# Transformer layer with gated conformer, windowed-attention and short-convolution branches, then feed-forward

A Trainium2 kernel in Tile, and a series of changes to it. Each change is traced through the code, then its result is given.

The weights arrive as 160 chunks of eight 128 by 128 blocks; `take` hands them out in order, and `prep` loads chunk c + 2 when chunk c is first taken and splits it into a `whi` and a `wlo` tile, four buffers each. TensorE forms each product from three matmuls over these halves into PSUM tiles of tag "ps" (eight buffers), and ScalarE and VectorE evacuate them into tiles of tag "t" (62 buffers). `slot()` is called between matmul groups: it runs the functions due at that slot number, starts one attention block from `starts`, and spends a budget on the queue `conv` of depthwise-convolution taps. The three branches are gated and merged, followed by an output projection, a gated feed-forward layer and a final norm. Data dependencies order the engines, and slots are granted within a tag in the order of first writes in the code.

## The inputs

The reference program's inputs, by name, type and shape:

~~~text
x: float32 [1, 512, 1024]
norm1_g: float32 [1, 1024]
w_in: float32 [1, 1024, 9216]
conf_dw_w: float32 [1, 31, 768]
conf_dw_b: float32 [1, 768]
conf_ln_g: float32 [1, 768]
conf_ln_b: float32 [1, 768]
w_conf_out: float32 [1, 768, 1024]
sc_dw_w: float32 [1, 3, 768]
w_sc_out: float32 [1, 768, 1024]
w_attn_out: float32 [1, 256, 1024]
w_o: float32 [1, 1024, 1024]
norm2_g: float32 [1, 1024]
w_up: float32 [1, 1024, 5632]
ffn_dw_w: float32 [1, 3, 5632]
w_down: float32 [1, 2816, 1024]
final_g: float32 [1024]
~~~

## The kernel

This version passes the check below.

~~~python
from collections import deque
from contextlib import ExitStack
import numpy as np
import concourse.bass as bass
import concourse.tile as tile
from concourse import mybir
from concourse._compat import with_exitstack
F32 = mybir.dt.float32
F32R = mybir.dt.float32r
AF = mybir.ActivationFunctionType
ALU = mybir.AluOpType
AX = mybir.AxisListType
P = 128
D = 1024
S = 512
KD = D // P
HEADS = 4
HD = 64
CONF = 768
KC = CONF // P
CONF_K = 31
DFF = 2816
KF = DFF // P
EPS = 1e-6
NEG = -1e30
N_HEADS_ALL = 12
UNIT = 8
N_UNITS = 1280
WARM = 10
GAP = 1
BUSY, FREE = 1.9, 3.0
G1, G2 = 0, 8
CW = 16
CB = CW + KC * CONF_K
LG = CB + KC
LB = LG + KC
SW = LB + KC
FW = SW + KC * 3
NPAR = FW + 2 * KF * 3
BRANCHES = (("w_sc_out", 2, KC), ("w_attn_out", 0, 2), ("w_conf_out", 1, KC))
def weight_units():
    aw = CONF // P
    a0, g0 = 18, 18 + aw
    b0, c0, x0 = 30, 36, 42
    gate0 = 48
    u = []
    for j in range(KC):
        for k in range(KD):
            u += [("w_in", k, a0 + j), ("w_in", k, g0 + j)]
    for g in range(3):
        for m in (0, 6):
            for p in range(2):
                u += [("w_in", k, m + 2 * g + p) for k in range(KD)]
        if g == 0:
            for k in range(KD):
                u += [("w_in", k, 12 + p) for p in range(2)]
    for k in range(KD):
        u += [("w_in", k, 14 + p) for p in range(4)]
    for j in range(KC):
        for m in (c0, x0, b0):
            u += [("w_in", k, m + j) for k in range(KD)]
    for name, br, n in BRANCHES:
        for s in range(KD + 1):
            if s < KD:
                u += [("w_in", k, gate0 + br * KD + s) for k in range(KD)]
            if s >= 1:
                u += [(name, k, s - 1) for k in range(n)]
    for j in range(KD):
        u += [("w_o", k, j) for k in range(KD)]
    for j in range(KF):
        for m in (j, KF + j):
            u += [("w_up", k, m) for k in range(KD)]
    for k in range(KF):
        u += [("w_down", k, c) for c in range(KD)]
    assert len(u) == N_UNITS
    return u
def score_bias():
    slopes = np.exp2(-8.0 * np.arange(1, N_HEADS_ALL + 1, dtype=np.float32) / np.float32(N_HEADS_ALL)).astype(np.float32)
    i = np.arange(P)
    out = np.zeros((4, P, 512), np.float32)
    q, k = i[:, None], np.arange(256)[None, :]
    steps = q + P - k
    ok = (steps >= 0) & (steps <= 128)
    for p in range(2):
        for h in range(2):
            b = np.where(ok, -(slopes[2 * p + h] * steps.astype(np.float32)), np.float32(NEG))
            out[p, :, h * 256 : (h + 1) * 256] = b
    s1 = i[:, None] - i[None, :]
    s2 = s1 // 4
    ok1 = (s1 >= 0) & (s1 <= 128)
    ok2 = (s1 >= 0) & (s2 <= 128) & (s1 % 4 == 0)
    for p in range(2):
        for h in range(2):
            b1 = np.where(ok1, -(slopes[4 + 2 * p + h] * (s1 * 4).astype(np.float32)), np.float32(NEG))
            b2 = np.where(ok2, -(slopes[8 + 2 * p + h] * (s2 * 16).astype(np.float32)), np.float32(NEG))
            out[2 + p, :, h * 256 : h * 256 + 128] = b1
            out[2 + p, :, h * 256 + 128 : (h + 1) * 256] = b2
    return out
def selector():
    s = np.zeros((4, 256), np.float32)
    for h in range(4):
        s[h, (h // 2) * 128 + (h % 2) * 64 : (h // 2) * 128 + (h % 2) * 64 + 64] = 1.0
    return s
@with_exitstack
def trunk(ctx: ExitStack, tc: tile.TileContext, xT, wts, par, bias, sel, ident, fg, out):
    nc = tc.nc
    cp = ctx.enter_context(tc.tile_pool(name="cp", bufs=1))
    wp = ctx.enter_context(tc.tile_pool(name="wp", bufs=3))
    tp = ctx.enter_context(tc.tile_pool(name="tp", bufs=62))
    sp = ctx.enter_context(tc.tile_pool(name="sp", bufs=2))
    pp = ctx.enter_context(tc.tile_pool(name="pp", bufs=8, space=bass.MemoryType.PSUM))
    V, A, T = nc.vector, nc.scalar, nc.tensor
    def t512(dt=F32, name="t", w=512):
        return tp.tile([P, w], dt, tag="t", name=name)
    def ps512(name="ps"):
        return pp.tile([P, 512], F32, tag="ps", name=name)
    chunks = {}
    def prep(c, pieces=1, load=True, work=True):
        n = UNIT * P // pieces
        cut = [slice(i * n, (i + 1) * n) for i in range(pieces)]
        if load:
            w32 = wp.tile([P, UNIT * P], F32, tag="w32", name=f"w32_{c}", bufs=4)
            hi = wp.tile([P, UNIT * P], F32R, tag="whi", name=f"whi_{c}", bufs=WB)
            lo = wp.tile([P, UNIT * P], F32R, tag="wlo", name=f"wlo_{c}", bufs=WB)
            for s in cut:
                nc.sync.dma_start(w32[:, s], wts[c][:, s])
            chunks[c] = (hi, lo)
            w32s[c] = w32
        if work:
            hi, lo = chunks[c]
            for s in cut:
                w_split(c, s)
    w32s = {}
    def w_split(c, s):
        hi, lo = (q[:, s] for q in chunks[c])
        A.copy(hi, w32s[c][:, s])
        V.tensor_tensor(out=lo, in0=w32s[c][:, s], in1=hi.bitcast(F32), op=ALU.subtract)
    WB = 4
    AHEAD = 2
    state = {"unit": 0, "prepped": 0}
    def take(n=1):
        u = state["unit"]
        c, o = divmod(u, UNIT)
        assert o + n <= UNIT
        while state["prepped"] <= min(c + AHEAD, N_UNITS // UNIT - 1):
            prep(state["prepped"])
            state["prepped"] += 1
        state["unit"] += n
        hi, lo = chunks[c]
        return hi[:, o * P : (o + n) * P], lo[:, o * P : (o + n) * P]
    def mm3(ps, w, x, first, last):
        T.matmul(ps, w[0], x[0], start=first, stop=False)
        T.matmul(ps, w[0], x[1], start=False, stop=False)
        T.matmul(ps, w[1], x[0], start=False, stop=last)
    ones32 = cp.tile([P, P], F32, name="ones32")
    V.memset(ones32, 1.0)
    ones = cp.tile([P, P], F32R, name="ones")
    A.copy(ones, ones32)
    zero = t512(F32R, "zero")
    V.memset(zero.bitcast(F32), 0.0)
    warm = ps512("warm")
    for _ in range(WARM):
        T.matmul(warm, zero[:, :P], zero, start=True, stop=True)
    par_sb = cp.tile([P, NPAR], F32, name="par_sb")
    def pc(i):
        return par_sb[:, i : i + 1]
    xts = [t512(name=f"xT{k}") for k in range(KD)]
    def load_x(k, eng=nc.sync):
        eng.dma_start(xts[k], xT[k])
    prep(0, 2, work=False)
    load_x(0, nc.scalar)
    nc.scalar.dma_start(par_sb, par)
    load_x(1)
    load_x(2)
    load_x(3)
    prep(1, 1, work=False)
    for k in range(4, KD):
        load_x(k)
    state["prepped"] = 2
    ident_sb = cp.tile([P, P], F32, name="ident_sb")
    nc.sync.dma_start(ident_sb, ident)
    sel32 = cp.tile([4, 256], F32, name="sel32")
    nc.sync.dma_start(sel32, sel)
    sel_sb = cp.tile([4, 256], F32R, name="sel_sb")
    def split(src, name, hi_scale=None):
        hi = t512(F32R, name + "h")
        lo = t512(F32R, name + "l")
        if hi_scale is None:
            A.copy(hi, src)
            V.tensor_tensor(out=lo, in0=src, in1=hi.bitcast(F32), op=ALU.subtract)
        else:
            A.activation(hi, src, AF.Copy, scale=hi_scale)
            V.scalar_tensor_tensor(out=lo, in0=src, scalar=hi_scale, in1=hi.bitcast(F32), op0=ALU.mult, op1=ALU.subtract)
        return hi, lo
    def tt(out, a, b, op):
        V.tensor_tensor(out=out, in0=a, in1=b, op=op)
    def sumup(parts, name):
        acc = t512(name=name + "acc")
        tt(acc, parts[0], parts[1], ALU.add)
        for q in parts[2:]:
            tt(acc, acc, q, ALU.add)
        return split(acc, name + "s")
    def colsum(hi, lo, name):
        ps = ps512(name + "ps")
        T.matmul(ps, ones, hi, start=True, stop=False)
        T.matmul(ps, ones, lo, start=False, stop=True)
        return ps
    def rsqrt_of(ps, n, name):
        a = t512(name=name + "a")
        V.tensor_scalar(out=a, in0=ps, scalar1=1.0 / n, scalar2=EPS, op0=ALU.mult, op1=ALU.add)
        y = t512(name=name + "y")
        A.activation(y, a, AF.Sqrt)
        r = t512(name=name + "r")
        V.reciprocal(out=r, in_=y)
        A.activation(y, r, AF.Square)
        V.scalar_tensor_tensor(out=y, in0=y, scalar=-0.5, in1=a, op0=ALU.mult, op1=ALU.mult)
        V.scalar_tensor_tensor(out=r, in0=y, scalar=1.5, in1=r, op0=ALU.add, op1=ALU.mult)
        return r
    class Queue:
        def __init__(self):
            self.q = deque()
        def add(self, fn, cost=0.7):
            self.q.append((cost, fn))
        credit = 0.0
        def run(self, budget):
            self.credit += budget
            while self.q and self.credit > 0:
                cost, fn = self.q.popleft()
                fn()
                self.credit -= cost
        def drain(self):
            self.run(1e9)
    due = {}
    now = [0]
    starts = deque()
    def later(n, fn):
        due.setdefault(now[0] + n, []).append(fn)
    def slot():
        now[0] += 1
        for fn in due.pop(now[0], ()):
            fn()
        if starts:
            starts.popleft()()
        conv.run(BUSY if due else FREE)
    xg = []
    for k in range(KD):
        w_split(k // 4, slice(k % 4 * 256, (k % 4 + 1) * 256))
        xg.append(split(xts[k], f"xg{k}", pc(G1 + k)))
    A.copy(sel_sb, sel32)
    box = {}
    def squares():
        sq = []
        for k in range(KD):
            q = t512(name=f"sq{k}")
            A.activation(q, xts[k], AF.Square)
            sq.append(q)
        return sumup(sq, "n1")
    def hn_of(k):
        def fn():
            y = t512(name=f"hy{k}")
            V.scalar_tensor_tensor(out=y, in0=xts[k], scalar=pc(G1 + k), in1=box["r1"], op0=ALU.mult, op1=ALU.mult)
            hn[k] = split(y, f"hn{k}")
        return fn
    hn = [None] * KD
    conv = Queue()
    apad = []
    cacc = [None] * KC
    def conf_in(j):
        pa, pg = ps512(f"pa{j}"), ps512(f"pg{j}")
        for k in range(KD):
            wa, wg = take(), take()
            mm3(pa, wa, xg[k], k == 0, k == KD - 1)
            mm3(pg, wg, xg[k], k == 0, k == KD - 1)
        return pa, pg
    def conf_gate(j, pa, pg):
        r1 = box["r1"]
        g = t512(name=f"cg{j}")
        tt(g, pg, r1, ALU.mult)
        A.activation(g, g, AF.Sigmoid)
        a = t512(name=f"ca{j}", w=512 + CONF_K - 1)
        V.memset(a[:, : CONF_K - 1], 0.0)
        av = a[:, CONF_K - 1 :]
        tt(av, pa, r1, ALU.mult)
        tt(av, av, g, ALU.mult)
        apad.append(a)
    def conv_tasks(j):
        def first():
            cacc[j] = t512(name=f"cc{j}")
            V.tensor_scalar(out=cacc[j], in0=apad[j][:, 0:512], scalar1=pc(CW + j * CONF_K), scalar2=pc(CB + j), op0=ALU.mult, op1=ALU.add)
        def tap(t):
            return lambda: V.scalar_tensor_tensor(
                out=cacc[j], in0=apad[j][:, t : t + 512], scalar=pc(CW + j * CONF_K + t), in1=cacc[j], op0=ALU.mult, op1=ALU.add
            )
        return [first] + [tap(t) for t in range(1, CONF_K)]
    conf = [None] * KC
    def ln_tasks():
        def mean_sum():
            parts = sumup(cacc, "lm")
            later(2, lambda: mean(parts))
        def mean(parts):
            ps = colsum(*parts, "lm")
            box["mu"] = t512(name="mu")
            A.activation(box["mu"], ps, AF.Copy, scale=1.0 / CONF)
            for i in range(3):
                later(1 + i, lambda i=i: centre(i))
        def centre(i):
            for j in (2 * i, 2 * i + 1):
                tt(cacc[j], cacc[j], box["mu"], ALU.subtract)
                q = t512(name=f"lq{j}")
                A.activation(q, cacc[j], AF.Square)
                box[f"lq{j}"] = q
            if i == 2:
                later(1, var_sum)
        def var_sum():
            parts = sumup([box[f"lq{j}"] for j in range(KC)], "lv")
            later(2, lambda: var(parts))
        def var(parts):
            box["lr"] = rsqrt_of(colsum(*parts, "lv"), CONF, "lv")
            for i in range(3):
                later(1 + i, lambda i=i: done(i))
        def done(i):
            for j in (2 * i, 2 * i + 1):
                tt(cacc[j], cacc[j], box["lr"], ALU.mult)
                y = t512(name=f"cy{j}")
                A.activation(y, cacc[j], AF.Silu, scale=pc(LG + j), bias=pc(LB + j))
                conf[j] = split(y, f"cf{j}")
        conv.add(mean_sum, 5)
    def perm(ap):
        return ap.rearrange("p (i c) -> p c i", c=4)
    def qk_tile(name, permuted):
        ps = ps512(name)
        for k in range(KD):
            mm3(ps, take(), hn[k], k == 0, k == KD - 1)
        hi, lo = t512(F32R, name + "h"), t512(F32R, name + "l")
        if permuted:
            v4 = lambda t: t.rearrange("p (c i) -> p c i", c=4)
            A.copy(v4(hi), perm(ps))
            tt(v4(lo), perm(ps), v4(hi.bitcast(F32)), ALU.subtract)
        else:
            A.copy(hi, ps)
            tt(lo, ps, hi.bitcast(F32), ALU.subtract)
        return hi, lo
    vt = {}
    U = {}
    stats = {}
    def v_tiles(s, n):
        w = []
        for k in range(KD):
            w.append(take(n // P))
        for t in range(4):
            ps = ps512(f"pv{s}{t}")
            for k in range(KD):
                if s == 0:
                    xh, xl = (q[:, t * P : (t + 1) * P] for q in hn[k])
                else:
                    xh, xl = (perm(q)[:, t] for q in hn[k])
                wh, wl = w[k]
                T.matmul(ps[:, :n], xh, wh, start=k == 0, stop=False)
                T.matmul(ps[:, :n], xl, wh, start=False, stop=False)
                T.matmul(ps[:, :n], xh, wl, start=False, stop=k == KD - 1)
            hi, lo = t512(F32R, f"v{s}{t}h"), t512(F32R, f"v{s}{t}l")
            A.copy(hi[:, :n], ps[:, :n])
            tt(lo[:, :n], ps[:, :n], hi[:, :n].bitcast(F32), ALU.subtract)
            vt[s, t] = (hi, lo)
            if s or t % 2:
                slot()
    def block(s, t, p, qk, nm, l):
        n = 128 if (s == 0 and t == 0) else 256
        sc = t512(name=f"sc{s}{t}{p}")
        scv = sc[:, : 2 * n].rearrange("p (h k) -> p h k", h=2)
        bv = bias_sb[2 * s + p].rearrange("p (h k) -> p h k", h=2)[:, :, 256 - n :]
        for h in range(2):
            ps = ps512(f"psc{s}{t}{p}{h}")
            rows = slice(h * HD, (h + 1) * HD)
            qs = slice(t * P, (t + 1) * P)
            ks = slice(max(t - 1, 0) * P, (t + 1) * P) if s == 0 else qs
            for i, (q, k) in enumerate(qk):
                o = ps[:, :n] if s == 0 else ps[:, i * P : (i + 1) * P]
                qh, ql = q[p][0][rows, qs], q[p][1][rows, qs]
                kh, kl = k[p][0][rows, ks], k[p][1][rows, ks]
                T.matmul(o, qh, kh, start=True, stop=False)
                T.matmul(o, qh, kl, start=False, stop=False)
                T.matmul(o, ql, kh, start=False, stop=True)
            V.scalar_tensor_tensor(out=scv[:, h], in0=ps[:, :n], scalar=HD**-0.5, in1=bv[:, h], op0=ALU.mult, op1=ALU.add)
        c0 = t * 4 + p * 2
        V.tensor_reduce(out=nm[:, c0 : c0 + 2], in_=scv, op=ALU.max, axis=AX.X, negate=True)
        for h in range(2):
            A.activation(scv[:, h], scv[:, h], AF.Exp, bias=nm[:, c0 + h : c0 + h + 1], accum_out=l[:, c0 + h : c0 + h + 1])
        later(GAP, lambda: block_t(s, t, p, n, sc, scv))
    def block_t(s, t, p, n, sc, scv):
        pt = ps512(f"pt{s}{t}{p}")
        nb = n // P
        for h in range(2):
            for b in range(nb):
                T.transpose(pt[:, (b * 2 + h) * P : (b * 2 + h + 1) * P], scv[:, h, b * P : (b + 1) * P], ident_sb)
        w = nb * 256
        hi, lo = t512(F32R, f"pth{s}{t}{p}"), t512(F32R, f"ptl{s}{t}{p}")
        A.copy(hi[:, :w], pt[:, :w])
        tt(lo[:, :w], pt[:, :w], hi[:, :w].bitcast(F32), ALU.subtract)
        later(1, lambda: block_v(s, t, p, nb, hi, lo))
    def block_v(s, t, p, nb, hi, lo):
        po = ps512(f"po{s}{t}{p}")
        for b in range(nb):
            if s == 0:
                vv, co = vt[0, max(t - 1, 0) + b], p * P
            else:
                vv, co = vt[1, t], b * 256 + p * P
            vh, vl = (q[:, co : co + P] for q in vv)
            bs = slice(b * 256, (b + 1) * 256)
            T.matmul(po[:, :256], vh, hi[:, bs], start=b == 0, stop=False)
            T.matmul(po[:, :256], vh, lo[:, bs], start=False, stop=False)
            T.matmul(po[:, :256], vl, hi[:, bs], start=False, stop=b == nb - 1)
        for h in range(2):
            rows = slice(h * HD, (h + 1) * HD)
            if s == 0:
                A.copy(U[s, p][rows, t * P : (t + 1) * P], po[rows, h * P : (h + 1) * P])
            else:
                A.copy(perm(U[s, p][rows])[:, t], po[rows, h * P : (h + 1) * P])
        if (s, t, p) == (1, 3, 1):
            later(1, combine_rows)
    def attn_tasks(s, qk):
        nm = sp.tile([P, 16], F32, tag=f"nm{s}", name=f"nm{s}")
        l = sp.tile([P, 16], F32, tag=f"l{s}", name=f"l{s}")
        stats[s] = (nm, l)
        for p in range(2):
            U[s, p] = t512(name=f"U{s}{p}")
        for t in range(4):
            for p in range(2):
                starts.append(lambda t=t, p=p: block(s, t, p, qk, nm, l))
    oT = [None, None]
    def combine_rows():
        rows = {}
        for i, nm in enumerate(("m", "l")):
            for s in range(2):
                ps = ps512(f"st{nm}{s}")
                for t in range(4):
                    T.transpose(ps[0:4, t * P : (t + 1) * P], stats[s][i][:, t * 4 : (t + 1) * 4], ident_sb)
                r = t512(name=f"row{nm}{s}")[0:4]
                if s == 0:
                    A.copy(r, ps[0:4])
                else:
                    A.copy(perm(r), ps[0:4].rearrange("p (c i) -> p c i", c=4))
                rows[nm, s] = r
        mn = t512(name="mn")[0:4]
        tt(mn, rows["m", 0], rows["m", 1], ALU.min)
        e = {}
        den = t512(name="den")[0:4]
        for s in range(2):
            d = rows["m", s]
            tt(d, mn, d, ALU.subtract)
            A.activation(d, d, AF.Exp)
            e[s] = d
            tt(rows["l", s], rows["l", s], d, ALU.mult)
        tt(den, rows["l", 0], rows["l", 1], ALU.add)
        V.reciprocal(out=den, in_=den)
        f = {}
        for s in range(2):
            tt(e[s], e[s], den, ALU.mult)
            hi, lo = t512(F32R, f"fh{s}")[0:4], t512(F32R, f"fl{s}")[0:4]
            A.copy(hi, e[s])
            tt(lo, e[s], hi.bitcast(F32), ALU.subtract)
            f[s] = (hi, lo)
        for p in range(2):
            later(3 + p, lambda p=p: combine_out(f, p))
    def combine_out(f, p):
        if True:
            for s in range(2):
                ps = ps512(f"F{s}{p}")
                T.matmul(ps, sel_sb[:, p * P : (p + 1) * P], f[s][0], start=True, stop=False)
                T.matmul(ps, sel_sb[:, p * P : (p + 1) * P], f[s][1], start=False, stop=True)
                tt(U[s, p], ps, U[s, p], ALU.mult)
            tt(U[0, p], U[0, p], U[1, p], ALU.add)
            oT[p] = split(U[0, p], f"oT{p}")
    short = [None] * KC
    def sc_in(j):
        pt = []
        for n in "cxb":
            ps = ps512(f"p{n}{j}")
            for k in range(KD):
                mm3(ps, take(), hn[k], k == 0, k == KD - 1)
            slot()
            pt.append(ps)
            if n == "c":
                c = t512(name=f"sc_c{j}")
                A.copy(c, ps)
            elif n == "x":
                tt(c, ps, c, ALU.mult)
                y = t512(name=f"sc_y{j}")
                A.activation(y, c, AF.Copy, scale=pc(SW + 3 * j + 2))
                for t in (1, 0):
                    d = 2 - t
                    V.scalar_tensor_tensor(
                        out=y[:, d:], in0=c[:, : 512 - d], scalar=pc(SW + 3 * j + t), in1=y[:, d:], op0=ALU.mult, op1=ALU.add
                    )
            else:
                tt(y, ps, y, ALU.mult)
                short[j] = split(y, f"sh{j}")
    got = {}
    for j in range(KC):
        got[j] = conf_in(j)
        if j == 0:
            parts = squares()
            continue
        if j == 1:
            box["r1"] = rsqrt_of(colsum(*parts, "n1"), D, "n1")
        for i in (0, 1) if j == 1 else (j,):
            conf_gate(i, *got[i])
        if j < 5:
            for k in (2 * j - 2, 2 * j - 1):
                hn_of(k)()
        if j % 2 == 1:
            for a, b in zip(conv_tasks(j - 1), conv_tasks(j)):
                conv.add(a)
                conv.add(b)
        conv.run(2.1)
    ln_tasks()
    bias_sb = []
    for i in range(4):
        t = t512(name=f"bias{i}")
        nc.sync.dma_start(t, bias[i])
        bias_sb.append(t)
    def qk_pair(g):
        out = []
        for m in "qk":
            o = []
            for p in range(2):
                o.append(qk_tile(f"{m}{g}{p}", g > 0))
                slot()
            out.append(o)
        return out
    qk0 = qk_pair(0)
    v_tiles(0, 256)
    attn_tasks(0, [qk0])
    qk12 = [qk_pair(1), qk_pair(2)]
    v_tiles(1, 512)
    attn_tasks(1, qk12)
    for j in range(KC):
        sc_in(j)
    mixed = [None] * KD
    def gate(j, br):
        ps = ps512(f"gt{j}{br}")
        for k in range(KD):
            mm3(ps, take(), hn[k], k == 0, k == KD - 1)
        g = t512(name=f"sg{j}{br}")
        A.activation(g, ps, AF.Sigmoid)
        return g
    def merge(j, br, g):
        ps = ps512(f"mo{j}{br}")
        x = {0: oT, 1: conf, 2: short}[br]
        for k in range(len(x)):
            mm3(ps, take(), x[k], k == 0, k == len(x) - 1)
        tt(g, ps, g, ALU.mult)
        if mixed[j] is None:
            mixed[j] = g
        else:
            tt(mixed[j], mixed[j], g, ALU.add)
        if br == BRANCHES[-1][1]:
            mixed[j] = split(mixed[j], f"mx{j}")
    for _, br, n in BRANCHES:
        if br == 0:
            assert oT[1] is not None
        if br == 1:
            assert conf[-1] is not None
        for s in range(KD + 1):
            if s < KD:
                g = gate(s, br)
                slot()
            if s >= 1:
                merge(s - 1, br, before)
                if n > 2:
                    slot()
            before = g
    assert not due
    xr = []
    for k in range(KD):
        t = t512(name=f"xr{k}")
        nc.sync.dma_start(t, xT[k])
        xr.append(t)
    xg2 = []
    sq2 = []
    x1 = []
    for j in range(KD):
        ps = ps512(f"wo{j}")
        for k in range(KD):
            mm3(ps, take(), mixed[k], k == 0, k == KD - 1)
        tt(xr[j], ps, xr[j], ALU.add)
        x1.append(xr[j])
        xg2.append(split(xr[j], f"xh{j}", pc(G2 + j)))
        q = t512(name=f"s2{j}")
        A.activation(q, xr[j], AF.Square)
        sq2.append(q)
        if j == 1:
            acc2 = t512(name="acc2")
            tt(acc2, sq2[0], sq2[1], ALU.add)
        elif j > 1:
            tt(acc2, acc2, q, ALU.add)
    h2 = [None] * KD
    x1t = [[None, None] for _ in range(4)]
    n2s = split(acc2, "n2s")
    def norm2():
        hi, lo = n2s
        ps = ps512("n2ps")
        T.matmul(ps, ones, hi, start=True, stop=False)
        T.matmul(ps, ones, lo, start=False, stop=True)
        box["r2"] = rsqrt_of(ps, D, "n2")
    def h2_of(k):
        y = t512(name=f"h2y{k}")
        V.scalar_tensor_tensor(out=y, in0=x1[k], scalar=pc(G2 + k), in1=box["r2"], op0=ALU.mult, op1=ALU.mult)
        h2[k] = split(y, f"h2{k}")
    def x1_rows(t, hf):
        ps = ps512(f"xt{t}{hf}")
        for i in range(4):
            T.transpose(ps[:, i * P : (i + 1) * P], x1[hf * 4 + i][:, t * P : (t + 1) * P], ident_sb)
        o = t512(name=f"x1t{t}{hf}")
        A.copy(o, ps)
        x1t[t][hf] = o
    RAW = 3
    ff = [None] * KF
    def up_mm(j, m, x):
        ps = ps512(f"up{m}{j}")
        for k in range(KD):
            mm3(ps, take(), x[k], k == 0, k == KD - 1)
        return ps
    def up_conv(j, m, ps, raw):
        w = FW + 3 * (m * KF + j)
        c = t512(name=f"uc{m}{j}")
        if raw:
            u = t512(name=f"uu{m}{j}")
            tt(u, ps, box["r2"], ALU.mult)
            ps = u
        A.activation(c, ps, AF.Copy, scale=pc(w + 2))
        for t in (1, 0):
            d = 2 - t
            V.scalar_tensor_tensor(out=c[:, d:], in0=ps[:, : 512 - d], scalar=pc(w + t), in1=c[:, d:], op0=ALU.mult, op1=ALU.add)
        return c
    KEEP = 3
    def f_split(k, hf):
        hi = t512(F32R, f"fh{k}{hf}")
        s = slice(hf * 256, (hf + 1) * 256)
        A.copy(hi[:, :256], ff[k][:, s])
        lo = hi[:, 256:]
        tt(lo, ff[k][:, s], hi[:, :256].bitcast(F32), ALU.subtract)
        return hi[:, :256], lo
    order = list(range(KF - 1, KF - 1 - KEEP, -1)) + list(range(KF - KEEP))
    use = [(k, 0) for k in range(KF)] + [(k, 1) for k in order]
    parts = {}
    def f_parts(n):
        for i in range(len(parts), min(n + 3, len(use))):
            parts[i] = f_split(*use[i])
        return parts[n]
    for j in range(KF):
        raw = j < RAW
        pss = []
        for m in range(2):
            pss.append(up_mm(j, m, xg2 if raw else h2))
            if j == m == 0:
                norm2()
        cs = [up_conv(j, m, pss[m], raw) for m in range(2)]
        A.activation(cs[0], cs[0], AF.Silu)
        f = t512(name=f"ff{j}")
        tt(f, cs[0], cs[1], ALU.mult)
        ff[j] = f
        if j == KF - 2:
            f_parts(0)
        if j < RAW:
            for k in range(j * KD // RAW, (j + 1) * KD // RAW):
                h2_of(k)
        elif j < RAW + 8:
            x1_rows((j - RAW) // 2, (j - RAW) % 2)
    fg_sb = [t512(name=f"fg{h}") for h in range(2)]
    for h in range(2):
        nc.sync.dma_start(fg_sb[h], fg[:, h * 512 : (h + 1) * 512].broadcast_to([P, 512]))
    base = state["unit"] // UNIT
    state["unit"] = None
    def wd(k):
        c = base + k
        while state["prepped"] <= min(c + AHEAD, N_UNITS // UNIT - 1):
            prep(state["prepped"])
            state["prepped"] += 1
        return chunks[c]
    def down(ps, f, w, t, first, last, pieces, which):
        fh, fl = (q[:, t * P : (t + 1) * P] for q in f)
        for i in which:
            h, a, n = pieces[i]
            wh, wl = (q[:, h * 512 + a : h * 512 + a + n] for q in w)
            o = ps[i][:, :n]
            T.matmul(o, fh, wh, start=first, stop=False)
            T.matmul(o, fl, wh, start=False, stop=False)
            T.matmul(o, fh, wl, start=False, stop=last)
    def rows_of(t, sums):
        a = sp.tile([P, 1], F32, tag="fa", name=f"fa{t}")
        r = sp.tile([P, 1], F32, tag="fr", name=f"fr{t}")
        z = sp.tile([P, 1], F32, tag="fz", name=f"fz{t}")
        tt(a, sums[0], sums[1], ALU.add)
        for q in sums[2:]:
            tt(a, a, q, ALU.add)
        V.tensor_scalar(out=a, in0=a, scalar1=1.0 / D, scalar2=EPS, op0=ALU.mult, op1=ALU.add)
        A.activation(z, a, AF.Sqrt)
        V.reciprocal(out=r, in_=z)
        tt(z, r, r, ALU.mult)
        V.scalar_tensor_tensor(out=z, in0=z, scalar=-0.5, in1=a, op0=ALU.mult, op1=ALU.mult)
        V.scalar_tensor_tensor(out=r, in0=z, scalar=1.5, in1=r, op0=ALU.add, op1=ALU.mult)
        return r
    HALVES = ((0, 0, 512), (1, 0, 512))
    THIRDS = ((0, 0, 512), (1, 0, 256), (1, 256, 256))
    def residual(t, n, ps, piece):
        h, a, w = piece
        q = x1t[t][h][:, a : a + w]
        tt(q, ps[n][:, :w], q, ALU.add)
        ss = sp.tile([P, 1], F32, tag=f"ss{n}", name=f"ss{t}{n}")
        junk = t512(name=f"jk{t}{n}")
        A.activation(junk[:, :w], q, AF.Square, accum_out=ss)
        return ss
    def finish(t, sums, pieces):
        h = pieces[0][0]
        tt(x1t[t][h], x1t[t][h], fg_sb[h], ALU.mult)
        r = rows_of(t, sums)
        for n, (h, a, w) in enumerate(pieces):
            q, g = x1t[t][h][:, a : a + w], fg_sb[h][:, a : a + w]
            if n == 0:
                A.activation(q, q, AF.Copy, scale=r)
            else:
                V.scalar_tensor_tensor(out=q, in0=q, scalar=r, in1=g, op0=ALU.mult, op1=ALU.mult)
            c = h * 512 + a
            nc.sync.dma_start(out[t * P : (t + 1) * P, c : c + w], q)
    acc = [[ps512(f"dn{t}{h}") for h in range(2)] for t in range(2)]
    for k in range(KF):
        f, w = f_parts(k), wd(k)
        for t in range(2):
            down(acc[t], f, w, t, k == 0, k == KF - 1, HALVES, range(2))
    for t in range(2):
        finish(t, [residual(t, n, acc[t], x) for n, x in enumerate(HALVES)], HALVES)
    acc = [[ps512(f"dn{2 + t}{h}") for h in range(2 + t)] for t in range(2)]
    def again(i):
        if i < KF and i not in done:
            done.add(i)
            prep(base + order[i])
    done = set(range(KEEP))
    tail = []
    for i, k in enumerate(order):
        for n in range(i, i + AHEAD + 1):
            again(n)
        f, w = f_parts(KF + i), chunks[base + k]
        if i < KF - KEEP:
            for t in range(2):
                pieces = THIRDS if t else HALVES
                down(acc[t], f, w, t, i == 0, False, pieces, range(len(pieces)))
        else:
            tail.append((f, w))
    for t in range(2):
        sums = []
        pieces = THIRDS if t else HALVES
        for n, x in enumerate(pieces):
            for i, (f, w) in enumerate(tail):
                down(acc[t], f, w, t, False, i == KEEP - 1, pieces, (n,))
            sums.append(residual(2 + t, n, acc[t], x))
        finish(2 + t, sums, pieces)
def pack_weights(a):
    mats = {n: a[n][0] for n in ("w_in", "w_conf_out", "w_sc_out", "w_attn_out", "w_o", "w_up", "w_down")}
    units = weight_units()
    out = np.empty((N_UNITS // UNIT, P, UNIT, P), np.float32)
    for i, (m, k, c) in enumerate(units):
        out[i // UNIT, :, i % UNIT, :] = mats[m][k * P : (k + 1) * P, c * P : (c + 1) * P]
    return out.reshape(N_UNITS // UNIT, P, UNIT * P)
def pack_params(a):
    def rows(v):
        return np.asarray(v).reshape(-1, P).T
    def taps(w):
        k, c = w.shape
        return np.transpose(w.reshape(k, c // P, P), (2, 1, 0)).reshape(P, -1)
    cols = [
        rows(a["norm1_g"][0]),
        rows(a["norm2_g"][0]),
        taps(a["conf_dw_w"][0]),
        rows(a["conf_dw_b"][0]),
        rows(a["conf_ln_g"][0]),
        rows(a["conf_ln_b"][0]),
        taps(a["sc_dw_w"][0]),
        taps(a["ffn_dw_w"][0]),
    ]
    return np.ascontiguousarray(np.concatenate(cols, axis=1))
def kernel(**inputs):
    import concourse.bacc as bacc
    from concourse.bass_utils import run_bass_kernel_spmd
    a = {k: np.asarray(v) for k, v in inputs.items()}
    arrays = {
        "xT": np.ascontiguousarray(a["x"][0].T).reshape(KD, P, S),
        "wts": pack_weights(a),
        "par": pack_params(a),
        "bias": score_bias(),
        "sel": selector(),
        "ident": np.eye(P, dtype=np.float32),
        "fg": np.ascontiguousarray(a["final_g"]).reshape(1, D),
    }
    nc = bacc.Bacc("TRN2", target_bir_lowering=False, num_devices=1)
    args = [nc.dram_tensor(n, v.shape, F32, kind="ExternalInput").ap() for n, v in arrays.items()]
    out = nc.dram_tensor("out", (S, D), F32, kind="ExternalOutput").ap()
    with tile.TileContext(nc) as tc:
        trunk(tc, *args, out)
    r = run_bass_kernel_spmd(nc, [arrays], core_ids=[0])
    return r.results[0]["out"].reshape(1, S, D)
~~~

## The check

Each version is built for the chip and then run in the instruction-level simulator with its race detector on. The run must end, and the outputs must be finite and agree with the reference within bounds. A version can fail by a data race (a PSUM bank conflict among them), a semaphore race, a deadlock, NaN or inf, wrong values, a read of memory that it has not written, or a refusal by the build. The simulator fills memory that was never written with NaN and refuses most reads of bytes that still belong to an earlier tile. Tile gives a tile its slot at its first write; tiles of one tag take their slots in the order in which the code first writes them, while other ready work may be reordered; a deadlock over slots is found when the kernel is built.

## Change 1, to the kernel above

This one passes the check and is taken as given; a later change starts from it.

~~~diff
--- before.py
+++ after.py
@@ -27,6 +27,8 @@
 UNIT = 8
 N_UNITS = 1280
 WARM = 10
+ENG=("DVE",)
+LATE = 0
 GAP = 1
 BUSY, FREE = 1.9, 3.0
 G1, G2 = 0, 8
@@ -131,6 +133,7 @@
             for s in cut:
                 w_split(c, s)
     w32s = {}
+    anchor = [None]
     def w_split(c, s):
         hi, lo = (q[:, s] for q in chunks[c])
         A.copy(hi, w32s[c][:, s])
@@ -226,7 +229,9 @@
             self.credit += budget
             while self.q and self.credit > 0:
                 cost, fn = self.q.popleft()
+                tc.cur_priority += LATE
                 fn()
+                tc.cur_priority -= LATE
                 self.credit -= cost
         def drain(self):
             self.run(1e9)
~~~

## Change 2, on top of change 1

~~~diff
--- before.py
+++ after.py
@@ -107,6 +107,8 @@
 def trunk(ctx: ExitStack, tc: tile.TileContext, xT, wts, par, bias, sel, ident, fg, out):
     nc = tc.nc
     cp = ctx.enter_context(tc.tile_pool(name="cp", bufs=1))
+    if ENG:
+        ctx.enter_context(tc.manual_schedule(engines={getattr(mybir.EngineType, e) for e in ENG}))
     wp = ctx.enter_context(tc.tile_pool(name="wp", bufs=3))
     tp = ctx.enter_context(tc.tile_pool(name="tp", bufs=62))
     sp = ctx.enter_context(tc.tile_pool(name="sp", bufs=2))
@@ -133,7 +135,6 @@
             for s in cut:
                 w_split(c, s)
     w32s = {}
-    anchor = [None]
     def w_split(c, s):
         hi, lo = (q[:, s] for q in chunks[c])
         A.copy(hi, w32s[c][:, s])
~~~

The change enters tc.manual_schedule for the engines in ENG, here DVE, before the pools other than cp are opened, and removes anchor. Two things are to be checked: whether each w_split subtraction that v_tiles(1, 512) issues can get its whi and wlo slots without a later DVE instruction, and whether each first write of a tag "t" tile can get one of 62 slots with DVE so ordered.

`v_tiles(1, 512)` makes its eight `take(n // P)` calls, chunks 26 to 29, before any matmul, and these calls also issue `w_split` for chunks 28 to 31. With `WB = 4`, chunks 26 to 29 fill `whi` and `wlo`, so chunk 30 needs the slots of chunk 26, whose last readers are the matmuls of `pv13`. DVE now keeps code order, so no DVE instruction behind chunk 30's subtraction runs before it.

The `tt` that first writes `v10l` stands behind it. Tag "t" is first written in code order, so `pth031`, written by `block_t` in the slot after t = 0, waits for `v10l` however many of the 62 buffers are free. `block_v` in the slot after t = 1 opens `po031`, whose first matmul reads `pth031`, and tag "ps" puts `po031` ahead of `pv12` and `pv13`.

So `pv13` waits for `po031`, `pth031`, `v10l`, chunk 30's subtraction, its `A.copy` into `whi`, and chunk 26's slot, which is not returned before `pv13` has read it. Chunks 30 to 33 keep all four `w32` buffers unsplit, so chunk 34's load stops too.

Verdict: it deadlocks.

Result: the version deadlocked.

~~~text
DeadlockException: Deadlock detected!
Tile whi_30_1530 (needed by I-1533, InstTensorCopy from kernel.py::140) is waiting for a slot of tag 'whi' of pool 'wp' (bufs=4); all of that tag's slots are held by whi_26_1379, whi_27_1448, whi_28_1518, whi_29_1524.
Tile w32_34_1829 (needed by I-1832, InstDMACopy from kernel.py::130) is waiting for a slot of tag 'w32' of pool 'wp' (bufs=4); all of that tag's slots are held by w32_30_1529, w32_31_1535, w32_32_1706, w32_33_1761.
If the tiles on a line above must be live at the same time, raise bufs= for their tag or give some of them another tag.
  line 804, in kernel: with tile.TileContext(nc) as tc:
~~~

## Change 3, to the kernel above

~~~diff
--- before.py
+++ after.py
@@ -27,6 +27,7 @@
 UNIT = 8
 N_UNITS = 1280
 WARM = 10
+EVERY = 1
 GAP = 1
 BUSY, FREE = 1.9, 3.0
 G1, G2 = 0, 8
@@ -131,10 +132,11 @@
             for s in cut:
                 w_split(c, s)
     w32s = {}
+    anchor = [None]
     def w_split(c, s):
         hi, lo = (q[:, s] for q in chunks[c])
         A.copy(hi, w32s[c][:, s])
-        V.tensor_tensor(out=lo, in0=w32s[c][:, s], in1=hi.bitcast(F32), op=ALU.subtract)
+        anchor[0] = V.tensor_tensor(out=lo, in0=w32s[c][:, s], in1=hi.bitcast(F32), op=ALU.subtract).ins
     WB = 4
     AHEAD = 2
     state = {"unit": 0, "prepped": 0}
@@ -239,7 +241,7 @@
         now[0] += 1
         for fn in due.pop(now[0], ()):
             fn()
-        if starts:
+        if starts and now[0] % EVERY == 0:
             starts.popleft()()
         conv.run(BUSY if due else FREE)
     xg = []
@@ -344,26 +346,27 @@
     U = {}
     stats = {}
     def v_tiles(s, n):
-        w = []
+        pss = [ps512(f"pv{s}{t}") for t in range(4)]
         for k in range(KD):
-            w.append(take(n // P))
-        for t in range(4):
-            ps = ps512(f"pv{s}{t}")
-            for k in range(KD):
+            wh, wl = take(n // P)
+            for t in range(4):
                 if s == 0:
                     xh, xl = (q[:, t * P : (t + 1) * P] for q in hn[k])
                 else:
                     xh, xl = (perm(q)[:, t] for q in hn[k])
-                wh, wl = w[k]
-                T.matmul(ps[:, :n], xh, wh, start=k == 0, stop=False)
-                T.matmul(ps[:, :n], xl, wh, start=False, stop=False)
-                T.matmul(ps[:, :n], xh, wl, start=False, stop=k == KD - 1)
+                o = pss[t][:, :n]
+                T.matmul(o, xh, wh, start=k == 0, stop=False)
+                T.matmul(o, xl, wh, start=False, stop=False)
+                T.matmul(o, xh, wl, start=False, stop=k == KD - 1)
+            if k % (2 if s else 4) == 1 and k < KD - 1:
+                slot()
+        for t in range(4):
+            ps = pss[t]
             hi, lo = t512(F32R, f"v{s}{t}h"), t512(F32R, f"v{s}{t}l")
             A.copy(hi[:, :n], ps[:, :n])
             tt(lo[:, :n], ps[:, :n], hi[:, :n].bitcast(F32), ALU.subtract)
             vt[s, t] = (hi, lo)
-            if s or t % 2:
-                slot()
+        slot()
     def block(s, t, p, qk, nm, l):
         n = 128 if (s == 0 and t == 0) else 256
         sc = t512(name=f"sc{s}{t}{p}")
~~~

The change makes k the outer loop of v_tiles with four open pss accumulations, moves its slot() calls, records each w_split subtraction in anchor, and gates starts by EVERY. Two things are to be checked: whether the four pss tiles and everything slot() opens between their matmuls fit the eight ps buffers, and whether the new slot() count leaves oT, conf and due complete where the asserts read them.

Each `ps512` tile is 512 fp32 per partition, one 2 KiB bank. In `v_tiles(1, 512)` the four `pss` tiles are first written at k = 0, and `slot()` runs after k = 1, 3 and 5. The eight slots of the two preceding `qk_pair` calls have emptied `starts`, so what remains is `po030` and `pt031` after k = 1 and `po031` after k = 3: 4 + 3 = 7 of 8, even with none returned. In `v_tiles(0, 256)`, `due` and `starts` are empty. The Trainium skill's PSUM page limits what a starting matmul clears to its own bank, so the interleaved sums survive.

`v_tiles` now calls `slot()` three and four times, and `EVERY` is 1. Blocks of `s == 1` start in slots 20 to 27, `combine_rows` runs in 30 and `combine_out` in 33 and 34; the `br == 0` assert follows slot 53. The 186 queued taps cost 130.2; budgets total 129.2 by slot 48 and 132.2 by slot 49, where `mean_sum` runs. `done(2)` sets `conf[5]` in slot 60, while the `br == 1` assert follows slot 61, and leaves `due` empty.

Verdict: it passes the check.

Result: the version passed the check.

## Change 4, on top of change 3

~~~diff
--- before.py
+++ after.py
@@ -228,7 +228,8 @@
             self.credit += budget
             while self.q and self.credit > 0:
                 cost, fn = self.q.popleft()
-                fn()
+                with tc.issue_after(anchor[0]):
+                    fn()
                 self.credit -= cost
         def drain(self):
             self.run(1e9)
~~~

The change runs each queued fn of Queue.run inside tc.issue_after(anchor[0]), ordering its DVE instructions behind the latest recorded w_split subtraction. Two things are to be checked: whether anchor[0] holds an instruction at the first conv.run and at every later one, and whether that subtraction can get its whi and wlo slots without any instruction that waits on the queued conv_tasks or mean_sum work.

The loop that builds `xg` calls `w_split` eight times for chunks 0 and 1, and each call stores its subtraction in `anchor[0]`. The first `conv.run` comes at j = 1 of the conformer loop, behind it. Later `prep` calls store newer subtractions and no line clears the list, so every `conv.run` finds an instruction: the split of chunk c + 2, where chunk c was taken last.

That split needs the `whi` and `wlo` slots of chunk c - 2, since `WB = 4`. Each `take` here is followed at once by its matmuls, in `v_tiles` too, so all readers of chunk c - 2 stand in the code before chunk c is taken. Queued work produces `cacc` and the sums of `mean_sum`; their first PE reader is `colsum` in `mean`, two slots after the last queued task. The matmuls of chunk c - 2 read `xg`, `hn` or `short`, and their tiles of tags "t" and "ps" are first written ahead of any `cacc` that this run opens. The subtraction therefore waits only on earlier code, and the new edges lead from later tasks back to it.

Verdict: it passes the check.

Result: the version passed the check.

## Change 5, on top of change 4

~~~diff
--- before.py
+++ after.py
@@ -367,7 +367,8 @@
             A.copy(hi[:, :n], ps[:, :n])
             tt(lo[:, :n], ps[:, :n], hi[:, :n].bitcast(F32), ALU.subtract)
             vt[s, t] = (hi, lo)
-        slot()
+            if s or t % 2:
+                slot()
     def block(s, t, p, qk, nm, l):
         n = 128 if (s == 0 and t == 0) else 256
         sc = t512(name=f"sc{s}{t}{p}")
@@ -799,7 +800,7 @@
     nc = bacc.Bacc("TRN2", target_bir_lowering=False, num_devices=1)
     args = [nc.dram_tensor(n, v.shape, F32, kind="ExternalInput").ap() for n, v in arrays.items()]
     out = nc.dram_tensor("out", (S, D), F32, kind="ExternalOutput").ap()
-    with tile.TileContext(nc) as tc:
+    with tile.TileContext(nc, linearize=True) as tc:
         trunk(tc, *args, out)
     r = run_bass_kernel_spmd(nc, [arrays], core_ids=[0])
     return r.results[0]["out"].reshape(1, S, D)
~~~

The change builds the TileContext with linearize=True and moves the last slot() of v_tiles into its evacuation loop, run when s or t % 2 holds. Two things are to be checked: whether the tag "t" tiles live at each first write in code order fit the 62 buffers of tp, and whether the unevacuated pss tiles and those slot() opens fit the eight ps buffers.

With `linearize=True` the tags must fit in code order. Tag "t" is fullest in `qk_pair(2)`. Before its second q tile these are live: `hn` 16, `bias_sb` 4, `apad` with `cacc` 7, `qk0` 8, `vt` 8, `qk_pair(1)` 8, the first q 2, `U` 2, one `pth`/`ptl` pair 2 and one `sc`, together 58. Its hi and lo make 60. The next slot's `block_v` returns a pair and `vt[0, 0]`, a new pair and `cacc[3]` open, and the first k tile reaches 61; then p = 0 of `qk0` goes. `sc_in` peaks at 59, so 62 suffice.

In `v_tiles(1, 512)` four `pss` tiles are open while the slots after k = 1 and 3 open two `po` and one `pt`: 7 of 8. The four evacuation slots find `starts` and `due` empty and run only taps, which use no "ps" tile; those of `v_tiles(0, 256)` do likewise.

Each `take` is consumed at once, so `prep` of chunk c + 2 meets only c and c + 1, three of four `whi` slots. `oT[1]` is set in slot 38 and `conf[5]` in slot 60, ahead of the asserts after slots 57 and 65.

Verdict: it passes the check.

Result: the version passed the check.
